# A change to a kernel

A Trainium2 kernel in Tile. Each change is traced through the code before it is run; then its result is given, and at the end why.

## The inputs

From the reference program:

~~~python
D_MODEL = 1024
BATCH = 1
SEQ = 256
DEPTH = 1
MIX_WIDTH = D_MODEL
HEAD_DIM = 64
SWA_Q_HEADS = 8
SWA_KV_HEADS = 2
SWA_GROUP = SWA_Q_HEADS // SWA_KV_HEADS
WINDOW = 128
BLOCK = 128
DIFF_HEADS = 4
DIFF_VDIM = 2 * HEAD_DIM
Q_BLOCK = 128
SWA_Q_COLS = SWA_Q_HEADS * HEAD_DIM
SWA_KV_COLS = SWA_KV_HEADS * HEAD_DIM
DIFF_QK_COLS = DIFF_HEADS * 2 * HEAD_DIM
DIFF_V_COLS = DIFF_HEADS * DIFF_VDIM
IN_COLS = SWA_Q_COLS + 2 * SWA_KV_COLS + 2 * DIFF_QK_COLS + DIFF_V_COLS
SWA_OUT = SWA_Q_HEADS * HEAD_DIM
DIFF_OUT = DIFF_HEADS * DIFF_VDIM
MEM_LEN = 256
CROSS_HEADS = 4
CROSS_HEAD_DIM = D_MODEL // CROSS_HEADS
D_FF = 4 * D_MODEL
ROPE_THETA = 10000.0
NORM_EPS = 1e-5
DEPTH_2 = 2
D_FF_2 = 2816
N_EVEN = (DEPTH_2 + 1) // 2
N_ODD = DEPTH_2 // 2
N_ADA = 9
EPS = 1e-6
NEG_INF = -1e30
CONV_WIDTH = 512
CONV_GROUPS = 8
CONV_TAPS = 3
MLA_HEADS = 8
MLA_NOPE = 64
MLA_ROPE = 32
MLA_V = 64
Q_LORA = 256
KV_LORA = 128
HY_IN = 3 * CONV_WIDTH + Q_LORA + KV_LORA + MLA_ROPE
def setup_inputs(seed=0):
    out = dict(first_inputs(seed))
    for name, value in second_inputs(seed + 1).items():
        if name != "x":
            out[name + "_2"] = value
    return out
def setup_inputs(seed=0):
    import zlib
    import numpy as np
    out = dict(_drawn_inputs(seed))
    spreads = {}
    factors = {'g_mix': 3.006,
     'sinks': 7.919,
     'lambda_q1': 3.711,
     'lambda_k2': 8.0,
     'g_diff': 4.324,
     'g_cross': 8.0,
     'g_mem': 8.0,
     'g_mlp': 3.185,
     'g_final': 2.747,
     'norm_g_2': 5.022,
     'final_g_2': 8.43,
     'hy_q_norm_2': 60.353,
     'hy_kv_norm_2': 64.0,
     'nsa_cmp_pe_2': 57.976,
     'nsa_gate_b_2': 64.0,
     'nsa_cmp_w1_2': 3.115}
    for name, (base, spread) in spreads.items():
        noise = np.random.default_rng([zlib.crc32(name.encode()), seed]).standard_normal(out[name].shape)
        drawn = base * np.exp(spread * noise) if base else spread * noise
        out[name] = __import__('jax').numpy.asarray(drawn.astype(out[name].dtype))
    for name, factor in factors.items():
        out[name] = (out[name] * factor).astype(out[name].dtype)
    return out
~~~

## The kernel

This version passes the check below. Parts that the changes do not touch are left out, as marked.

~~~python
import math
from collections import deque
from contextlib import ExitStack
import numpy as np
import concourse.bass as bass
import concourse.tile as tile
from concourse import mybir
import concourse._compat as _compat
def _warn_once_fixed(msg, *args, **kwargs):
    pass
_compat.warn_once_per_call_stack = _warn_once_fixed
_compat.log.warn_once_per_call_stack = _warn_once_fixed
F = mybir.dt.float32
R = mybir.dt.float32r
B16 = mybir.dt.bfloat16
I32 = mybir.dt.int32
AF = mybir.ActivationFunctionType
OP = mybir.AluOpType
AX = mybir.AxisListType
P = 128
S = 256
D = 1024
KD = D // P
DFF1 = 4096
DFF2 = 2816
NEG = -1e30
# ... lines 27 to 32 stand in the diff
def _units(seq):
    T, _, n = seq.shape
    per = 2048 // n
    assert T % per == 0
    u = seq.reshape(T // per, per, P, n).transpose(0, 2, 1, 3)
    return np.ascontiguousarray(u).reshape(T // per, P, per * n)
def pack_pairs(w):
    t = _tiles(w)
    K, M = t.shape[:2]
# ... lines 42 to 46 left out
def pack_rows(w, kk):
    K, M = w.shape
# ... lines 49 to 90 left out
    parts = [w[:, 1536:1920], z(64), w[:, 1920:1952], z(32)]
# ... lines 92 to 113 left out
    col = [cols(g("c_2")[0])]
# ... lines 115 to 125 left out
    row = np.concatenate([g("sinks")[0], g("lambda_q1")[0], g("lambda_k1")[0],
                          g("lambda_q2")[0], g("lambda_k2")[0], g("nsa_gate_b_2")[0]])
# ... lines 128 to 130 left out
def constants():
    p = np.arange(P)
    eye = np.eye(P, dtype=np.float32)
# ... lines 134 to 159 left out
    parts = [eye, perm64, permM, kz,
# ... lines 161 to 165 left out
        self.at, o = {}, 0
# ... lines 167 to 170 left out
COLP = Slices([("c", 8), ("g_mix", 8), ("g_cross", 8), ("g_mem", 8), ("g_mlp", 8), ("g_final", 8),
               ("final_g", 8), ("norm_g", 48), ("ada_b", 144), ("conv", 12), ("q_norm", 2),
               ("kv_norm", 1), ("g_diff", 1), ("pe", 32), ("w2k", 128), ("w2v", 128)])
ROWP = Slices([("sinks", 8), ("lq1", 64), ("lk1", 64), ("lq2", 64), ("lk2", 64), ("gate_b", 48)])
CST = Slices([("eye", 128), ("perm64", 128), ("permM", 128), ("kz", 32),
# ... lines 176 to 182 stand in the diff
        if j >= len(b) or (i < len(a) and i * len(b) <= j * len(a)):
# ... lines 184 to 189 left out
class Kernel:
    def __init__(self, tc, ctx, dram, out):
        self.tc, self.nc, self.dram, self.out = tc, tc.nc, dram, out
# ... lines 193 to 200 left out
    def g(self, name, dt=F, shape=None):
        return self.gp.tile(shape or [P, S], dt, name=name, tag="g")
    def w(self, name, shape, dt=F, tag=None, bufs=2):
        return self.work.tile(shape, dt, name=name, tag=tag or name, bufs=bufs)
    def t(self, name, shape=None, dt=F):
        return self.work.tile(shape or [P, S], dt, name=name, tag="t", bufs=9)
    def c(self, name, shape, dt=F):
        return self.const.tile(shape, dt, name=name, tag=name)
    def ps(self, name, shape, tag, bufs=2, dt=F):
        return self.psum.tile(shape, dt, name=name, tag=tag, bufs=bufs)
    def act(self, out, in_, func=AF.Copy, **k):
        return self.nc.scalar.activation(out, in_, func, **k)
# ... lines 213 to 218 left out
    def split(self, hi, lo, src):
        self.act(hi, src)
        self.nc.vector.tensor_tensor(lo, src, hi.bitcast(F), OP.subtract)
    def mm(self, out, lhsT, rhs, start=True, stop=True):
        self.nc.tensor.matmul(out, lhsT, rhs, start=start, stop=stop, skip_group_check=True)
    def mm3(self, out, w, x, start, stop, swap=False):
# ... lines 225 to 227 left out
            prod = [(xh, wh), (xh, wl), (xl, wh)]
# ... lines 229 to 295 stand in the diff
        total = npairs * kc * 2
        for s0 in range(0, total, sub_tiles):
            def fn(hi, lo, s0=s0):
                for t in range(s0, s0 + sub_tiles):
# ... lines 300 to 302 left out
                        state["ps"] = self.ps("mm", [P, 2, S], "mm")
# ... lines 304 to 312 left out
    def singles(self, name, x, kc, evac, nm=8):
        steps, state = [], {}
        for s0 in range(0, nm * kc, 8):
# ... lines 316 to 319 left out
                        state["ps"] = self.ps("mm", [P, S], "mm")
# ... lines 321 to 328 left out
    def rowsteps(self, name, x, width, evac, unit0=0, nk=8, kk=4, sub_k=2):
        steps, state = [], {}
        for k0 in range(0, nk, sub_k):
            def fn(hi, lo, k0=k0):
                if k0 == 0:
                    state["ps"] = [self.ps("mm", [P, 512], "mm") for _ in range(2)]
                for k in range(k0, k0 + sub_k):
                    o = (k - k0) * width
                    for tb in range(2):
                        t = slice(tb * P, tb * P + P)
                        self.mm3(state["ps"][tb][:, :width], (hi[:, o:o + width], lo[:, o:o + width]),
                                 (x[0](k)[:, t], x[1](k)[:, t]), start=k == 0, stop=k == nk - 1, swap=True)
                if k0 + sub_k == nk:
                    for tb in range(2):
                        evac(tb, state["ps"][tb])
# ... lines 344 to 412 stand in the diff
        return steps
    def h_alloc(self):
        hi = self.work.tile([P, KD, S], R, name="hhi", tag="hhi", bufs=1)
        lo = self.work.tile([P, KD, S], R, name="hlo", tag="hlo", bufs=1)
        self.h = (hi, lo)
    def h_dst(self):
        def dst(c):
            if c == 0:
                self.h_alloc()
            return self.h[0][:, c, :], self.h[1][:, c, :]
        return dst
    def h_src(self):
        return (lambda k: self.h[0][:, k, :], lambda k: self.h[1][:, k, :])
    def take(self, n):
        out = []
        while self.fill and (n > 0 or self.fill[0].unit is None):
            s = self.fill.popleft()
            out.append(s)
            if s.unit is not None:
                n -= 1
        return out
    def take_all(self, r):
        out = []
        while self.fill and self.fill[0].tag <= r:
            out.append(self.fill.popleft())
        return out
    def ada_steps(self, l):
        st = {}
        steps = []
        M = self.M[l]
        def unit(u):
            def fn(raw):
                if u == 0:
# ... lines 446 to 467 stand in the diff
                        self.nc.vector.tensor_add(
                            M[:, s, 4 * jh:4 * jh + 4], tp[:, :, 32 * g + r],
                            self.ada_b[:, l, s, 4 * jh:4 * jh + 4])
                for s in (2 * r, 2 * r + 1):
# ... lines 472 to 475 left out
                    elif s in (2, 8):
                        self.nc.vector.tensor_scalar(M[:, s, :], M[:, s, :], 0.5, None, op0=OP.mult)
            return fn
        for u in range(36):
            s = Step(unit(u), (f"ada{l}", u), raw=True)
            s.tag = 10 * l + min(u // 8, 4)
            steps.append(s)
# ... lines 483 to 488 stand in the diff
        ps = self.ps("sc", [P, 3, P], tag)
        if mask == "caus":
            self.mm(ps[:, 0:3:2, :], self.identb, self.mask[:, 0:3:2, :], start=True, stop=False)
        else:
            self.mm(ps, self.identb, self.mask, start=True, stop=False)
        self.mm(ps[:, 0, :], q[:, :P], kz[:, :P], start=False, stop=True)
        self.mm(ps[:, 1:3, :], q[:, P:], kz, start=False, stop=True)
        return ps
    def softmax(self, ps, sink=None, factor=None):
# ... lines 498 to 522 left out
        ps = self.ps("pT", [P, 3, P], "T")
# ... lines 524 to 531 left out
    def rope(self, ps, C, Sn, perm, scale):
        raw = self.t("ra")
        self.act(raw, ps)
        def fin(outs):
# ... lines 536 to 545 left out
    def split_out(self, ps, name, scale=None):
        hi, lo = self.g(name + "h", R), self.g(name + "l", R)
# ... lines 548 to 557 left out
        return t
# ... lines 559 to 569 stand in the diff
        self.kzm, self.cadd, self.cmul = k("kz"), k("cadd"), k("cmul")
        self.inv, self.sgn = k("inv"), k("sgn")
        self.norm_g = self.col("norm_g").rearrange("p (l s c) -> p l s c", l=2, s=3)
        self.ada_b = self.col("ada_b").rearrange("p (l s c) -> p l s c", l=2, s=9)
        self.mods = [self.c(f"M{l}", [P, 9, 8]) for l in range(2)]
        self.ones = self.c("ones", [P, P])
        nc.vector.memset(self.ones, 1.0)
        self.eps = {}
        for e in (1e-5, 1e-6):
# ... lines 579 to 606 stand in the diff
        two_pi = 2 * math.pi
# ... lines 608 to 614 left out
        for n in range(2):
            pos = self.t("posf")
# ... lines 617 to 628 left out
            self.act(kf, ang, AF.Abs)
# ... lines 630 to 635 stand in the diff
        d = self.w("lam", [P, 2], bufs=1)
        for n in range(2):
            t = self.w("lamt", [P, 64], bufs=1)
            nc.vector.tensor_mul(t, self.row(f"lq{n + 1}"), self.row(f"lk{n + 1}"))
            nc.vector.tensor_reduce(d[:, n:n + 1], t, AX.X, OP.add)
        self.act(d, d, AF.Exp)
        self.lam = self.c("lamc", [P, 1])
        nc.vector.tensor_sub(self.lam, d[:, 0:1], d[:, 1:2])
# ... lines 644 to 654 stand in the diff
        def mdst(c):
# ... lines 656 to 663 stand in the diff
        C = lambda: self.tab[0]
# ... lines 665 to 674 left out
        def fin_in(pr):
            def fn():
                al = slice(0, P)
                if pr == 0:
                    kz[0], kz[1] = self.zeroed("kz0", 0), self.zeroed("kz1", 1)
                    pend.pop((0, 0))([(slice(0, 64), kz[0]), (slice(64, P), kz[1])])
                    tp = self.ps("vaT", [P, 2, P], "T")
# ... lines 682 to 701 left out
        ins = self.pairs("w_in", h, KD, evac_in, npairs=7)
# ... lines 703 to 716 left out
        def sS(hd):
            def fn():
                j, kv = hd % 4, hd // 4
                ps = self.scores(qr[j], kz[kv], mask="swa")
                p, r = self.softmax(ps, sink=hd)
                self.scale_p(p, r)
                sw[hd] = p
            return Step(fn)
        def sT(hd):
            def fn():
                sw[hd] = self.transp(sw[hd])
            return Step(fn)
        def sP(hd, j, kv):
            def fn():
                if kv == 0:
                    sw["o"] = self.ps("o", [P, S], "O", bufs=1)
                v = lambda tb: va[0][:, tb * P + 64 * kv:tb * P + 64 * kv + 64]
                self.pv(sw["o"][64 * kv:64 * kv + 64, :], v(0), v(1), sw.pop(hd))
                if kv == 1:
                    o[j] = self.split_out(sw["o"], "o")
# ... lines 737 to 749 stand in the diff
        steps += msteps
        steps += merge(seq[cut:], att)
# ... lines 752 to 768 left out
            def fn():
                df[hd] = self.transp(df[hd])
# ... lines 771 to 800 left out
            def fn():
                tp = self.ps("odT", [P, 2, P], "T")
                od = dall["o"][hd]
                for tb in range(2):
                    nc.tensor.transpose(tp[:, tb, :], od[:, tb * P:tb * P + P], self.eye)
                o[4 + hd] = self.split_out(tp.rearrange("p a b -> p (a b)"), "o", scale=self.gd)
# ... lines 807 to 824 left out
        def evac_cv(half):
            def fn(tb, ps):
                for n in range(2):
                    t = cv[tb, 2 * half + n] = self.g("cv")
                    self.copy(t, ps[:, n * S:(n + 1) * S])
            return fn
        csteps = self.pairs("w_ck", hms, KD, evac_ck, npairs=4)
# ... lines 832 to 851 stand in the diff
                t = cq[2 * pr + m] = self.g("cq")
                self.act(t, ps[:, m, :], AF.Copy, scale=1.0 / 16)
        cqs = self.pairs("w_cq", h, KD, evac_cq, npairs=4)
# ... lines 855 to 870 left out
        def xT(hd):
            def fn():
                tp = self.ps("pT", [P, 2, S], "T")
# ... lines 874 to 882 left out
            def fn():
                t = xa.pop(hd)
                for dc in range(2):
                    ps = self.ps("o", [P, S], "O", bufs=1)
                    for n in range(2):
                        self.mm(ps, cv[n, hd][:, dc * P:dc * P + P], t[n], start=n == 0, stop=n == 1)
                    o[2 * hd + dc] = self.split_out(ps, "o")
            return Step(fn)
        xatt = []
        for n in range(4 + 2):
            if n < 4:
                xatt += [xS(n, 0), xS(n, 1)]
            if 1 <= n < 5:
                xatt += [xT(n - 1)]
            if 2 <= n:
                xatt += [xP(n - 2)]
# ... lines 899 to 906 stand in the diff
                t = self.t("ft")
# ... lines 908 to 910 left out
                self.split(gh, gl, t)
                gg[2 * pr + m] = (gh, gl)
# ... lines 913 to 942 stand in the diff
            self.act(s, ps[:, 0, :], AF.Silu)
            nc.vector.tensor_mul(s, ps[:, 1, :], s)
            gh, gl = self.g("gh", R), self.g("gl", R)
# ... lines 946 to 959 stand in the diff
        pend, q, kz, v = {}, {}, {}, {}
        tab = lambda: self.tab[1]
        def evac_z(pr, ps):
            for m in range(2):
                i = 2 * pr + m
                src = ps[:, m, :]
                if i < 3:
# ... lines 967 to 975 stand in the diff
                    c, b = divmod(i - 4, 3)
                    if b == 0:
                        t = z["u"] = self.t("cu")
                        self.act(t, src)
                    elif b == 1:
# ... lines 981 to 983 left out
                    else:
# ... lines 985 to 991 left out
                        hi, lo = self.g("yh", R), self.g("yl", R)
                        self.split(hi, lo, a)
                        y[c] = (hi, lo)
        zs = self.pairs("hy_in", h, KD, evac_z, npairs=8)
        def kr_fin():
            t = z["kr"] = self.g("krr")
            pend.pop("kr")([(slice(0, P), t)])
        def qdst(c):
            cqn[c] = (self.g("cqh", R), self.g("cql", R))
            return cqn[c]
# ... lines 1002 to 1013 stand in the diff
                pend[2 * pr + m] = self.rope(ps[:, m, :], *tab(), self.permM, scale)
        def fin_q(pr):
            def fn():
                for m in range(2):
                    t = q[2 * pr + m] = self.g("q")
                    pend.pop(2 * pr + m)([(slice(0, P), t)])
# ... lines 1020 to 1030 left out
                ps = self.ps("mm", [P, 512], "mm")
# ... lines 1032 to 1039 left out
        at, sw = [], {}
        def mS(hd):
            def fn():
                ps = self.scores(q[hd], kz[hd])
                p, r = self.softmax(ps)
                self.scale_p(p, r)
                sw[hd] = p
            return Step(fn)
        def mT(hd):
            def fn():
                sw[hd] = self.transp(sw[hd])
            return Step(fn)
        def mP(hd):
            def fn():
                e = hd % 2
                if e == 0:
                    sw["o"] = self.ps("o", [P, S], "O", bufs=1)
                vv = lambda tb: v[tb][hd // 4][:, (hd % 4) * 64:(hd % 4) * 64 + 64]
                self.pv(sw["o"][64 * e:64 * e + 64, :], vv(0), vv(1), sw.pop(hd))
# ... lines 1059 to 1074 stand in the diff
        out = []
        for n, s in enumerate(ss):
# ... lines 1077 to 1079 left out
    def nsa(self):
# ... lines 1081 to 1088 stand in the diff
        def evac_in(pr, ps):
            if pr == 0:
                for m in range(2):
                    t = kb[m] = [self.g("kb"), self.g("kb")]
                    src = ps[:, m, :]
# ... lines 1094 to 1107 left out
        ins = self.pairs("nsa_in", h, KD, evac_in, npairs=6)
        gate = {}
# ... lines 1110 to 1196 left out
        def cT(half):
            def fn():
                s = cmp.pop(("p", half))
                tp = self.ps("cT", [P, 2, P], "T")
                for tb in range(2):
                    nc.tensor.transpose(tp[:, tb, :], s[:, tb].rearrange("p j n -> p (j n)"), self.eye)
                t = cmp["pT", half] = self.g("cpT")
                self.copy(t, tp.rearrange("p a b -> p (a b)"))
# ... lines 1205 to 1207 left out
            def fn():
                ps = self.scores(q[j], kz[b, g])
                gv = gate["g"].rearrange("p t (h b) -> p t h b", b=3)
                p, r = self.softmax(ps, factor=gv[:, :, 8 * g + j, 1 + b])
                self.scale_p(p, r)
                sw[j, g, b] = p
            return Step(fn)
        def nT(j, g, b):
            def fn():
                sw[j, g, b] = self.transp(sw[j, g, b])
            return Step(fn)
        def nP(j, g, b):
            def fn():
                if g == 0 and b == 0:
                    ps = sw["o"] = self.ps("o", [P, S], "O", bufs=1)
                    self.mm(ps, cmp["v"][j % 4 // 2][:, j % 2, :], cmp["pT", j // 4], start=True, stop=False)
                v = lambda tb: vt[tb][:, b * P + 64 * g:b * P + 64 * g + 64]
                self.pv(sw["o"][64 * g:64 * g + 64, :], v(0), v(1), sw.pop((j, g, b)), start=False, stop=b == 1)
                if g == 1 and b == 1:
                    o[j] = self.split_out(sw["o"], "o")
# ... lines 1228 to 1291 stand in the diff
        k = Kernel(tc, ctx, dram, out)
        ctx.enter_context(tc.manual_schedule())
        k.build()
def kernel(**inputs):
# ... lines 1296 to 1299 left out
    dram = {}
    for n, a in arrays.items():
        dram[n] = nc.dram_tensor(n, a.shape, mybir.dt.from_np(a.dtype), kind="ExternalInput").ap()
# ... lines 1303 to 1308 left out
~~~

## The check

Each version is built for the chip and then run in the instruction-level simulator with its race detector on. The run must end, and the outputs must be finite and agree with the reference within bounds. A version can fail by a data race, a semaphore race, a deadlock, NaN or inf, wrong values, a read of memory that it has not written, or a refusal by the build. The simulator fills memory that was never written with NaN and refuses most reads of bytes that still belong to an earlier tile. Tile gives a tile its slot at its first write; tiles of one tag take their slots in the order in which the code first writes them, while other ready work may be reordered; a deadlock over slots is found when the kernel is built. The race detector takes semaphore waits and drains, with what follows from them, as order. Queue order serves between TensorE's matmuls and transposes, except in the row-tile case below; on another engine it does not order a compute instruction's write after an earlier compute instruction's read, whatever the distance. It also counts as data races, when nothing orders them, two engines on one PSUM bank and 32-partition quadrant, reads included; two matmuls from different row tiles of one tiling mode into one bank and quadrant; and two Pool instructions in which different Q7 cores both read or both write the same 16 partitions, the cores being counted from each operand's start partition. A wait on an engine's compute instruction covers its earlier compute instructions. Most reads of SBUF or PSUM bytes last written under another tensor's name are refused, padding included.

## Change 1, to the kernel above

~~~diff
--- before.py
+++ after.py
@@ -27,6 +27,7 @@
 RAW_BUFS = 5
 SPLIT_BUFS = 5
 SPLIT_AHEAD = 3
+LEAD = 2
 def _tiles(w):
     K, M = w.shape
     return w.reshape(K // P, P, M // P, P).transpose(0, 2, 1, 3)
@@ -176,7 +177,7 @@
               ("cadd", 32), ("cmul", 32), ("inv", 2), ("sgn", 2)])
 class Step:
     def __init__(self, fn, unit=None, sub=None, raw=False):
-        self.fn, self.unit, self.sub, self.raw = fn, unit, sub, raw
+        self.fn, self.unit, self.sub, self.raw, self.late = fn, unit, sub, raw, 0
 def merge(a, b):
     out, i, j = [], 0, 0
     while i < len(a) or j < len(b):
@@ -229,67 +230,67 @@
         for n, (l, r) in enumerate(prod):
             self.mm(out, l, r, start=start and n == 0, stop=stop and n == 2)
     def stream_init(self, steps):
-        self.order, seen = [], None
+        entries, seen, nreg = [], None, 0
         for s in steps:
             if s.unit is not None and s.unit != seen:
-                self.order.append((s.unit, s.raw, []))
+                entries.append([(nreg + LEAD, 0) if s.raw else (nreg, 1), s.unit, s.raw, []])
+                nreg += not s.raw
                 seen = s.unit
             if s.sub is not None:
-                self.order[-1][2].append(s.sub)
+                entries[-1][3].append(s.sub)
+        self.order = sorted(range(len(entries)), key=lambda e: entries[e][0])
+        self.entries = entries
         self.live, self.raws, self.next_dma = 0, {}, 0
-        self.subs = [(u, n, len(o[2])) for u, o in enumerate(self.order) for n in range(len(o[2]))]
-        self.next_split, self.cur = 0, -1
+        self.subs = [(e, n, len(x[3])) for e, x in enumerate(entries) for n in range(len(x[3]))]
+        self.next_split = 0
         self.parts = {}
-    def issue(self):
-        while self.live < RAW_BUFS and self.next_dma < len(self.order):
-            (name, idx), raw, subs = self.order[self.next_dma]
+    def issue(self, upto=RAW_BUFS):
+        while self.live < upto and self.next_dma < len(self.order):
+            e = self.order[self.next_dma]
+            name, idx = self.entries[e][1]
             src = self.dram[name]
             n = src.shape[-1]
             t = self.rawp.tile([P, 2048], F, name="raw", tag="raw")
-            self.nc.sync.dma_start(t[:, :n], src[idx] if len(src.shape) == 3 else src)
-            self.raws[self.next_dma] = t
+            self.nc.sync.dma_start(t[:, :n], src[idx])
+            self.raws[e] = t
             self.next_dma += 1
             self.live += 1
     def pump(self, must):
-        upto = must + SPLIT_AHEAD
-        while self.next_split <= upto and self.next_split < len(self.subs):
-            u, n, cnt = self.subs[self.next_split]
+        while self.next_split <= must + SPLIT_AHEAD and self.next_split < len(self.subs):
+            e, n, cnt = self.subs[self.next_split]
             self.issue()
-            if u >= self.next_dma:
+            if e not in self.raws:
                 assert self.next_split > must
                 break
-            a, b = self.order[u][2][n]
-            src = self.raws[u][:, a:b]
+            a, b = self.entries[e][3][n]
             hi = self.hp.tile([P, 1024], R, name="whi", tag="whi")
             lo = self.hp.tile([P, 1024], R, name="wlo", tag="wlo")
-            self.split(hi[:, :b - a], lo[:, :b - a], src)
+            self.split(hi[:, :b - a], lo[:, :b - a], self.raws[e][:, a:b])
             self.parts[self.next_split] = (hi, lo)
             if n == cnt - 1:
-                del self.raws[u]
+                del self.raws[e]
                 self.live -= 1
             self.next_split += 1
             self.issue()
     def run(self, steps):
         self.stream_init(steps)
-        self.issue()
-        u, seen, s_i = -1, None, -1
+        e, seen, s_i = -1, None, -1
         for s in steps:
             if s.unit is not None and s.unit != seen:
-                u += 1
+                e += 1
                 seen = s.unit
             if s.raw:
                 self.issue()
-                s.fn(self.raws.pop(u))
+                s.fn(self.raws.pop(e))
                 self.live -= 1
                 self.issue()
             elif s.sub is not None:
                 s_i += 1
                 self.pump(s_i)
-                hi, lo = self.parts.pop(s_i)
-                s.fn(hi, lo)
+                s.fn(*self.parts.pop(s_i))
             else:
                 s.fn()
-        assert u == len(self.order) - 1
+        assert e == len(self.entries) - 1
     def pairs(self, name, x, kc, evac, unit0=0, npairs=None):
         steps, state = [], {}
         sub_tiles = 8
@@ -344,69 +345,105 @@
             u, r = divmod(k0, kk)
             steps.append(Step(fn, (name, unit0 + u), (r * width, (r + sub_k) * width)))
         return steps
-    def norm_part(self, st, c, n, xc):
-        sq = self.t("sq")
-        self.act(sq, xc, AF.Square)
-        if n == 1:
-            st["last"] = sq
-        elif c == 0:
-            st["acc"] = sq
-        elif c < n - 1:
-            acc = self.t("acc")
-            self.nc.vector.tensor_add(acc, st["acc"], sq)
-            st["acc"] = acc
-        else:
-            st["last"] = sq
+    def norm_part(self, st, c, n, xc, gain):
+        nc = self.nc
+        if c == max(0, n - 3):
+            nc.scalar.preload_act_table(AF.Sqrt)
+        gains = st.get("two")
+        for key in ("", "2") if gains else ("",):
+            sq = self.t("sq")
+            if key:
+                self.act(sq, xc, AF.Square, scale=gains(c))
+            else:
+                self.act(sq, xc, AF.Square)
+            if c == n - 1:
+                st["last" + key] = sq
+            elif c == 0:
+                st["acc" + key] = sq
+            else:
+                acc = self.t("acc")
+                nc.vector.tensor_add(acc, st["acc" + key], sq)
+                st["acc" + key] = acc
+        if gains:
+            return
+        xg = self.g("xg")
+        nc.gpsimd.tensor_scalar(xg, xc, gain(c), None, op0=OP.mult)
+        st.setdefault("xg", []).append(xg)
     def norm_sum(self, st, width, eps):
         nc = self.nc
-        nc.scalar.preload_act_table(AF.Sqrt)
-        ps = self.ps("ssum", [P, 2], "O", bufs=1)
-        src = [x for x in (st.get("acc"), st["last"]) if x is not None]
-        first = True
-        for n, sq in enumerate(src):
+        two = "two" in st
+        ps = self.ps("ssum", [P, 4], "O", bufs=1)
+        order = [(k, o) for k in ("acc", "last") for o in ((0, 1) if two else (0,))
+                 if k + ("2" if o else "") in st]
+        for n, (k, o) in enumerate(order):
+            sq = st[k + ("2" if o else "")]
             for tb in range(2):
-                self.mm(ps[:, tb:tb + 1], sq[:, tb * P:tb * P + P], self.ones[:, :1], start=first,
-                        stop=n == len(src) - 1)
-                first = False
-        sd = self.w("sd", [P, 2])
-        self.act(sd, ps, AF.Sqrt, scale=1.0 / width, bias=self.eps[eps])
-        rr = self.w("rr", [P, 2])
-        nc.vector.reciprocal(rr, sd)
-        dg = self.t("dg")
-        for tb in range(2):
-            nc.vector.tensor_scalar(dg[:, tb * P:tb * P + P], self.eye, rr[:, tb:tb + 1], None, op0=OP.mult)
-        st["dg"] = dg
-        return st
+                self.mm(ps[:, 2 * o + tb:2 * o + tb + 1], sq[:, tb * P:tb * P + P], self.ones[:, :1],
+                        start=n == 0 and tb == 0, stop=k == "last")
+        def inverse(src, e, name):
+            sd = self.w("sd", [P, 2])
+            self.act(sd, src, AF.Sqrt, scale=1.0 / width, bias=self.eps[e])
+            rr = self.w(name, [P, 2])
+            nc.vector.reciprocal(rr, sd)
+            return rr
+        def diag(rr):
+            dg = self.t("dg")
+            for tb in range(2):
+                nc.vector.tensor_scalar(dg[:, tb * P:tb * P + P], self.eye, rr[:, tb:tb + 1], None, op0=OP.mult)
+            return dg
+        rr = inverse(ps[:, 0:2], eps, "rr")
+        if two:
+            v = self.w("v2", [P, 2])
+            nc.vector.tensor_mul(v, rr, rr)
+            nc.vector.tensor_tensor(v, ps[:, 2:4], v, OP.mult)
+            r2 = inverse(v, 1e-6, "rr2")
+            nc.vector.tensor_mul(r2, r2, rr)
+            st["dg"] = diag(r2)
+            st["dg1"] = diag(rr)
+        else:
+            st["dg"] = diag(rr)
     def norm_bc(self, st):
         rb = self.ps("rb", [P, S], "S")
         self.mm(rb, self.ones, st["dg"])
         st["rb"] = rb
-    def norm_apply(self, st, c, xc, gain, shift, hi, lo):
+    def norm_apply(self, st, n, shift, dst):
         nc = self.nc
-        t = self.t("nt")
-        nc.vector.scalar_tensor_tensor(t, xc, gain, st["rb"], op0=OP.mult, op1=OP.mult)
-        if shift is None:
-            self.split(hi, lo, t)
-        else:
-            self.act(hi, t, AF.Identity, bias=shift)
-            nc.vector.scalar_tensor_tensor(lo, t, shift, hi.bitcast(F), op0=OP.add, op1=OP.subtract)
-    def norm_steps(self, st, x, n, width, eps, gain, shift, dst, fill=(1, 1, 1), part=False, table=None):
+        lo_of = []
+        for c in range(n):
+            t = self.t("nt")
+            if "two" in st:
+                nc.vector.scalar_tensor_tensor(t, self.x[:, c, :], st["gain"](c), st["rb"],
+                                               op0=OP.mult, op1=OP.mult)
+            else:
+                nc.vector.tensor_tensor(t, st["xg"][c], st["rb"], OP.mult)
+            hi, lo = dst(c)
+            if shift is None:
+                self.act(hi, t)
+                lo_of.append((nc.vector.tensor_tensor, (lo, t, hi.bitcast(F), OP.subtract), {}))
+            else:
+                sh = shift(c)
+                self.act(hi, t, AF.Identity, bias=sh)
+                lo_of.append((nc.vector.scalar_tensor_tensor, (lo, t, sh, hi.bitcast(F)),
+                              dict(op0=OP.add, op1=OP.subtract)))
+            if c:
+                f, a, k = lo_of[c - 1]
+                f(*a, **k)
+        f, a, k = lo_of[-1]
+        f(*a, **k)
+    def norm_steps(self, st, n, width, eps, shift, dst, fill=(1, 1, 1), part=None, table=None, after=None):
         steps = []
         if part:
-            def f0():
-                for c in range(n):
-                    self.norm_part(st, c, n, x(c))
-            steps.append(Step(f0))
+            steps.append(Step(part))
         steps += self.take(fill[0])
         steps.append(Step(lambda: self.norm_sum(st, width, eps)))
         steps += self.take(fill[1])
         def f2():
             self.norm_bc(st)
+            self.norm_apply(st, n, shift, dst)
             if table is not None:
                 self.nc.scalar.preload_act_table(table)
-            for c in range(n):
-                hi, lo = dst(c)
-                self.norm_apply(st, c, x(c), gain(c), shift(c) if shift else None, hi, lo)
+            if after is not None:
+                after()
             st.clear()
         steps.append(Step(f2))
         steps += self.take(fill[2])
@@ -446,22 +483,29 @@
                     st["ps"] = self.ps("ada", [P, 512], "ada", bufs=1)
                 for b in range(4):
                     if u < 32:
-                        r, k, g = u // 8, u % 8, b
-                    else:
-                        r, k, g = 4, 2 * (u - 32) + b // 2, b % 2
-                    self.mm(st["ps"][32 * g:32 * g + 32, :], self.Z[:, k, 31 - r:63 - r],
-                            raw[:, b * 512:(b + 1) * 512], start=u == 0,
-                            stop=u == (35 if g < 2 else 31))
+                        r, k, w = u // 8, u % 8, 512
+                        self.mm(st["ps"][32 * b:32 * b + 32, :], self.Z[:, k, 31 - r:63 - r],
+                                raw[:, b * 512:(b + 1) * 512], start=u == 0, stop=u == 31)
+                        continue
+                    for kk in range(2):
+                        k = 2 * (u - 32) + kk
+                        self.mm(st["ps"][32 * b:32 * b + 32, :256], self.Z[:, k, 27:59],
+                                raw[:, kk * 1024 + b * 256:kk * 1024 + (b + 1) * 256], start=False, stop=u == 35)
             return fn
         def post(r):
             def fn():
+                M.have.update((2 * r, 2 * r + 1))
                 sb = self.w("adasb", [P, 512], tag="big", bufs=1)
                 self.act(sb, st["ps"])
                 tp = self.ps("adat", [P, 4, P], "T")
                 for c in range(4):
                     self.nc.tensor.transpose(tp[:, c, :], sb[:, c * P:(c + 1) * P], self.eye)
+                if r == 4:
+                    for g in range(4):
+                        self.nc.vector.tensor_add(M[:, 8, 2 * g:2 * g + 2], tp[:, 0:2, 32 * g + 4],
+                                                  self.ada_b[:, l, 8, 2 * g:2 * g + 2])
                 for s in (2 * r, 2 * r + 1):
-                    if s > 8:
+                    if s >= 8:
                         continue
                     for jh in range(2):
                         g = (2 * s + jh) % 4
@@ -483,6 +527,7 @@
             if u % 8 == 7 or u == 35:
                 s = Step(post(min(u // 8, 4)))
                 s.tag = 10 * l + min(u // 8, 4)
+                s.late = 2
                 steps.append(s)
         return steps
     def scores(self, q, kz, tag="S", mask="caus"):
@@ -559,11 +604,15 @@
     def load_consts(self):
         nc = self.nc
         colp = self.c("colp", [P, COLP.size])
-        nc.sync.dma_start(colp, self.dram["colp"])
         cst = self.c("cst", [P, CST.size])
+        self.x = self.c("x", [P, KD, S])
+        for c in range(0, KD, 2):
+            nc.sync.dma_start(self.x[:, c:c + 2, :], self.dram["xT"][:, c:c + 2, :])
+            if c == 0:
+                nc.sync.dma_start(colp, self.dram["colp"])
         nc.sync.dma_start(cst, self.dram["cst"])
-        self.x = self.c("x", [P, KD, S])
-        nc.sync.dma_start(self.x, self.dram["xT"])
+        self.issue(1)
+        self.late_loads()
         self.col = lambda n: colp[:, COLP.at[n][0]:COLP.at[n][1]]
         k = lambda n: cst[:, CST.at[n][0]:CST.at[n][1]]
         self.eye, self.perm64, self.permM = k("eye"), k("perm64"), k("permM")
@@ -579,28 +628,33 @@
             t = self.c(f"eps{e}", [P, 1])
             nc.vector.memset(t, e)
             self.eps[e] = t
-        self.Z = self.c("Z", [P, 8, 63])
-        nc.gpsimd.memset(self.Z, 0.0)
-        self.act(self.Z[:, :, 31], self.col("c"), AF.Silu)
-        self.identb = self.c("identb", [P, P], B16)
-        nc.vector.tensor_copy(self.identb, self.eye)
-    def late_consts(self):
+    def late_loads(self):
         nc = self.nc
         rowp = self.c("rowp", [P, ROWP.size])
+        self.posi = self.w("posi", [P, 2, S], I32, tag="big", bufs=1)
+        nc.sync.dma_start(self.posi, self.dram["pos"])
         nc.sync.dma_start(rowp, self.dram["rowp"])
         self.row = lambda n: rowp[:, ROWP.at[n][0]:ROWP.at[n][1]]
-        self.posi = self.w("posi", [P, 2, S], I32, tag="big", bufs=1)
-        nc.sync.dma_start(self.posi, self.dram["pos"])
-        mv = self.c("maskvz", [P, 7, P], B16)
-        mvf = mv.rearrange("p a b -> p (a b)")
+        self.issue(2)
+        self.mtmp = []
         for n, e in ((0, 384), (384, 640), (640, 896)):
             t = self.w("mtmp", [P, 384], tag="p", bufs=4)
             nc.sync.dma_start(t[:, :e - n], self.dram["cstb"][:, n:e])
-            nc.gpsimd.tensor_copy(mvf[:, n:e], t[:, :e - n])
-        self.mask, self.vzm = mv[:, 0:3, :], mv[:, 3:7, :]
+            self.mtmp.append((t, n, e))
+        self.issue(4)
         self.mem = [self.g(f"mem{c}") for c in range(KD)]
         for c in range(KD):
             nc.sync.dma_start(self.mem[c], self.dram["memT"][:, c, :])
+        self.issue()
+    def late_consts(self):
+        nc = self.nc
+        mv = self.c("maskvz", [P, 7, P], B16)
+        mvf = mv.rearrange("p a b -> p (a b)")
+        for t, n, e in self.mtmp:
+            nc.gpsimd.tensor_copy(mvf[:, n:e], t[:, :e - n])
+        self.mask, self.vzm = mv[:, 0:3, :], mv[:, 3:7, :]
+        self.identb = self.c("identb", [P, P], B16)
+        nc.gpsimd.tensor_copy(self.identb, self.eye)
     def rope_tables(self):
         nc = self.nc
         self.tab = []
@@ -630,6 +684,9 @@
             self.act(cs, kf, AF.Sin, scale=-1.0, bias=hpi)
             nc.vector.tensor_scalar(sn, sn, self.sgn[:, n:n + 1], None, op0=OP.mult)
             self.tab.append((cs, sn))
+        self.Z = self.c("Z", [P, 8, 63])
+        nc.gpsimd.memset(self.Z, 0.0)
+        self.act(self.Z[:, :, 31], self.col("c"), AF.Silu)
         self.sinks = self.row("sinks")
         self.nsinks = self.c("nsinks", [P, 8])
         nc.vector.tensor_scalar(self.nsinks, self.sinks, -1.0, None, op0=OP.mult)
@@ -644,11 +701,15 @@
         nc.vector.tensor_scalar(self.lam, self.lam, 0.8 - 0.6, None, op0=OP.add)
     def first_block(self):
         nc = self.nc
-        steps = [Step(self.load_consts), Step(self.late_consts)]
+        steps = [Step(self.load_consts)]
         st = {}
         xs = lambda c: self.x[:, c, :]
         gcol = lambda n: (lambda c: self.col(n)[:, c:c + 1])
-        steps += self.norm_steps(st, xs, KD, D, 1e-5, gcol("g_mix"), None, self.h_dst(), fill=(5, 1, 1), part=True)
+        def first_part():
+            for c in range(KD):
+                self.norm_part(st, c, KD, xs(c), gcol("g_mix"))
+        steps += self.norm_steps(st, KD, D, 1e-5, None, self.h_dst(), fill=(0, 0, 0), part=first_part)
+        steps.append(Step(self.late_consts))
         steps.append(Step(self.rope_tables))
         h = self.h_src()
         hm = {}
@@ -656,8 +717,10 @@
             hm[c] = (self.g(f"hmh{c}", R), self.g(f"hml{c}", R))
             return hm[c]
         stm = {}
-        msteps = self.norm_steps(stm, lambda c: self.mem[c], KD, D, 1e-5, gcol("g_mem"), None, mdst,
-                                 fill=(0, 0, 0), part=True, table=AF.Exp)
+        def mem_part():
+            for c in range(KD):
+                self.norm_part(stm, c, KD, self.mem[c], gcol("g_mem"))
+        msteps = self.norm_steps(stm, KD, D, 1e-5, None, mdst, fill=(0, 0, 0), part=mem_part, table=AF.Exp)
         hms = (lambda k: hm[k][0], lambda k: hm[k][1])
         qr, kz, va, qd, kd, vd = {}, {}, {}, {}, {}, {}
         pend = {}
@@ -737,13 +800,13 @@
             return Step(fn)
         heads = [(j, kv) for j in range(4) for kv in range(2)]
         att = []
-        for n in range(8 + 3):
+        for n in range(8 + 4):
             if n < 8:
                 att.append(sS(heads[n][0] + 4 * heads[n][1]))
-            if 1 <= n < 9:
-                att.append(sT(heads[n - 1][0] + 4 * heads[n - 1][1]))
-            if 3 <= n:
-                j, kv = heads[n - 3]
+            if 2 <= n < 10:
+                att.append(sT(heads[n - 2][0] + 4 * heads[n - 2][1]))
+            if 4 <= n:
+                j, kv = heads[n - 4]
                 att.append(sP(j + 4 * kv, j, kv))
         cut = 3 * 3
         steps += seq[:cut]
@@ -832,20 +895,19 @@
         for half in range(2):
             csteps += self.rowsteps("w_cv", hms, 512, evac_cv(half), unit0=2 * half)
         steps += merge(csteps, datt)
-        def residual(st, gain=None):
+        def residual(st, gate, gain):
             def evac(m, ps):
                 xc = self.x[:, m, :]
-                if gain is None:
+                if gate is None:
                     nc.vector.tensor_add(xc, ps, xc)
                 else:
-                    nc.vector.scalar_tensor_tensor(xc, ps, gain(m), xc, op0=OP.mult, op1=OP.add)
-                self.norm_part(st, m, KD, xc)
+                    nc.vector.scalar_tensor_tensor(xc, ps, gate(m), xc, op0=OP.mult, op1=OP.add)
+                self.norm_part(st, m, KD, xc, gain)
             return evac
         self.residual = residual
         osrc = (lambda k: o[k][0], lambda k: o[k][1])
-        steps += self.singles("w_out", osrc, KD, residual(st))
-        steps += self.norm_steps(st, xs, KD, D, 1e-5, gcol("g_cross"), None, self.h_dst(), fill=(1, 1, 2),
-                                 table=AF.Exp)
+        steps += self.singles("w_out", osrc, KD, residual(st, None, gcol("g_cross")))
+        steps += self.norm_steps(st, KD, D, 1e-5, None, self.h_dst(), fill=(1, 1, 2), table=AF.Exp)
         cq = {}
         def evac_cq(pr, ps):
             for m in range(2):
@@ -899,8 +961,8 @@
         steps += cqs[:4]
         steps += merge(cqs[4:], xatt[:2])
         steps += merge(xatt[2:], self.take(8))
-        steps += self.singles("w_co", osrc, KD, residual(st))
-        steps += self.norm_steps(st, xs, KD, D, 1e-5, gcol("g_mlp"), None, self.h_dst(), fill=(1, 1, 2))
+        steps += self.singles("w_co", osrc, KD, residual(st, None, gcol("g_mlp")))
+        steps += self.norm_steps(st, KD, D, 1e-5, None, self.h_dst(), fill=(1, 1, 2))
         gg = {}
         def evac_up(pr, ps):
             for m in range(2):
@@ -913,30 +975,35 @@
         gsrc = (lambda k: gg[k][0], lambda k: gg[k][1])
         self.gg, self.gsrc = gg, gsrc
         mlp = self.pairs("w_up", h, KD, evac_up, npairs=16)
-        mlp += self.singles("w_down", gsrc, 32, residual(st))
+        M = self.M[0]
+        def two():
+            st["two"] = gcol("g_final")
+            g2 = self.c("g2", [P, KD])
+            nc.vector.tensor_mul(g2, self.col("g_final"), M[:, 1, :])
+            st["gain"] = lambda c: g2[:, c:c + 1]
         rest = self.take_all(4)
-        steps += merge(mlp[:56], rest) + mlp[56:]
-        steps += self.take(1)
-        steps.append(Step(lambda: self.norm_sum(st, D, 1e-5)))
-        steps += self.take(1)
-        def fin():
-            self.norm_bc(st)
-            rb = st["rb"]
-            st.clear()
+        steps += merge(mlp, rest)
+        steps.append(Step(two))
+        steps += self.singles("w_down", gsrc, 32, residual(st, None, None))
+        self.st = st
+        def keep_x():
+            rb = self.ps("rb1", [P, S], "S")
+            self.mm(rb, self.ones, st["dg1"])
             for c in range(KD):
                 nc.vector.scalar_tensor_tensor(xs(c), xs(c), self.col("g_final")[:, c:c + 1], rb,
                                                op0=OP.mult, op1=OP.mult)
-                self.norm_part(st, c, KD, xs(c))
-        steps.append(Step(fin))
-        self.st = st
+        self.keep_x = keep_x
         return steps
     def ff(self, l, f, fill):
         st, nc = self.st, self.nc
         M = self.M[l]
         s0 = 0 if f == 0 else 6
         xs = lambda c: self.x[:, c, :]
-        steps = self.norm_steps(st, xs, KD, D, 1e-6, lambda c: M[:, s0 + 1, c:c + 1],
-                                lambda c: M[:, s0, c:c + 1], self.h_dst(), fill=fill, table=AF.Silu)
+        first = (l, f) == (0, 0)
+        steps = self.norm_steps(st, KD, D, 1e-5 if first else 1e-6, lambda c: M[:, s0, c:c + 1], self.h_dst(),
+                                fill=fill, table=AF.Silu, after=self.keep_x if first else None)
+        nxt = {(0, 0): lambda c: self.M[0][:, 4, c:c + 1], (0, 1): lambda c: self.M[1][:, 1, c:c + 1],
+               (1, 0): lambda c: self.M[1][:, 4, c:c + 1], (1, 1): lambda c: self.col("final_g")[:, c:c + 1]}[l, f]
         gg = self.gg
         def evac(pr, ps):
             s = self.t("ft")
@@ -946,14 +1013,14 @@
             self.split(gh, gl, s)
             gg[pr] = (gh, gl)
         steps += self.pairs(f"w13_{l}{f}", self.h_src(), KD, evac, npairs=22)
-        steps += self.singles(f"w2_{l}{f}", self.gsrc, 22, self.residual(st, lambda m: M[:, s0 + 2, m:m + 1]))
+        steps += self.singles(f"w2_{l}{f}", self.gsrc, 22, self.residual(st, lambda m: M[:, s0 + 2, m:m + 1], nxt))
         return steps
     def hybrid(self):
         st, nc = self.st, self.nc
         M = self.M[0]
         xs = lambda c: self.x[:, c, :]
-        steps = self.norm_steps(st, xs, KD, D, 1e-6, lambda c: M[:, 4, c:c + 1], lambda c: M[:, 3, c:c + 1],
-                                self.h_dst(), fill=(1, 1, 2), table=AF.Exp)
+        steps = self.norm_steps(st, KD, D, 1e-6, lambda c: M[:, 3, c:c + 1], self.h_dst(), fill=(1, 1, 2),
+                                table=AF.Exp)
         h = self.h_src()
         z, y, cqn, ckvn = {}, {}, {}, {}
         stq, stk = {}, {}
@@ -967,9 +1034,9 @@
                     t = z[i] = self.g("z")
                     self.act(t, src)
                     if i < 2:
-                        self.norm_part(stq, i, 2, t)
+                        self.norm_part(stq, i, 2, t, lambda c: self.col("q_norm")[:, c:c + 1])
                     else:
-                        self.norm_part(stk, 0, 1, t)
+                        self.norm_part(stk, 0, 1, t, lambda c: self.col("kv_norm"))
                 elif i == 3:
                     pend["kr"] = self.rope(src, *tab(), self.permM, 1.0)
                 else:
@@ -1002,12 +1069,10 @@
         def kdst(c):
             ckvn[c] = (self.g("ckh", R), self.g("ckl", R))
             return ckvn[c]
-        nq = self.norm_steps(stq, lambda c: z[c], 2, 256, 1e-6, lambda c: self.col("q_norm")[:, c:c + 1], None,
-                             qdst, fill=(0, 0, 0))
-        nk = self.norm_steps(stk, lambda c: z[2], 1, 128, 1e-6, lambda c: self.col("kv_norm")[:, c:c + 1], None,
-                             kdst, fill=(0, 0, 0), table=AF.Exp)
+        nq = self.norm_steps(stq, 2, 256, 1e-6, None, qdst, fill=(0, 0, 0))
+        nk = self.norm_steps(stk, 1, 128, 1e-6, None, kdst, fill=(0, 0, 0), table=AF.Exp)
         steps += zs[:4]
-        steps += zs[4:5] + [nq[0], nk[0], Step(kr_fin)] + zs[5:6] + [nq[1], nk[1]]
+        steps += zs[4:5] + [nq[0], nk[0], Step(kr_fin)] + zs[5:6] + [nq[1], nk[1]] + self.take(2)
         scale = 96 ** -0.5
         def evac_q(pr, ps):
             for m in range(2):
@@ -1059,16 +1124,16 @@
                 if e == 1:
                     y[4 + hd // 2] = self.split_out(sw["o"], "o")
             return Step(fn)
-        for n in range(8 + 3):
+        for n in range(8 + 4):
             if n < 8:
                 at.append(mS(n))
-            if 1 <= n < 9:
-                at.append(mT(n - 1))
-            if 3 <= n:
-                at.append(mP(n - 3))
-        steps += merge(at, zs[8:])
+            if 2 <= n < 10:
+                at.append(mT(n - 2))
+            if 4 <= n:
+                at.append(mP(n - 4))
+        steps += merge(at, merge(zs[8:], self.take(6)))
         ysrc = (lambda k: y[k][0], lambda k: y[k][1])
-        steps += self.singles("hy_out", ysrc, KD, self.residual(st, lambda m: M[:, 5, m:m + 1]))
+        steps += self.singles("hy_out", ysrc, KD, self.residual(st, lambda m: M[:, 5, m:m + 1], lambda c: M[:, 7, c:c + 1]))
         return steps
     def uq_steps(self, qsrc, evac_q, fin_q):
         ss = self.pairs("hy_uq", qsrc, 2, evac_q, npairs=4)
@@ -1081,8 +1146,8 @@
         st, nc = self.st, self.nc
         M = self.M[1]
         xs = lambda c: self.x[:, c, :]
-        steps = self.norm_steps(st, xs, KD, D, 1e-6, lambda c: M[:, 4, c:c + 1], lambda c: M[:, 3, c:c + 1],
-                                self.h_dst(), fill=(1, 1, 2), table=AF.Silu)
+        steps = self.norm_steps(st, KD, D, 1e-6, lambda c: M[:, 3, c:c + 1], self.h_dst(), fill=(1, 1, 2),
+                                table=AF.Silu)
         h = self.h_src()
         kb, kz, q, vt, o = {}, {}, {}, {}, {}
         cmp = {}
@@ -1228,64 +1293,69 @@
             return Step(fn)
         items = [(j, g, b) for j in range(8) for b in range(2) for g in range(2)]
         att = []
-        for n in range(len(items) + 3):
+        for n in range(len(items) + 4):
+            if n == len(items) // 2:
+                half = len(att)
             if n < len(items):
                 att.append(nS(*items[n]))
-            if 1 <= n < len(items) + 1:
-                att.append(nT(*items[n - 1]))
-            if n == 1:
-                att.append(cS(0))
-            if n == 2:
-                att.append(cT(0))
-            if n == 17:
-                att.append(cS(1))
-            if n == 18:
-                att.append(cT(1))
-            if 3 <= n:
-                att.append(nP(*items[n - 3]))
+            if 2 <= n < len(items) + 2:
+                att.append(nT(*items[n - 2]))
+            if n in (1, 17):
+                att.append(cS(n // 17))
+            if n in (3, 19):
+                att.append(cT(n // 17))
+            if 4 <= n:
+                att.append(nP(*items[n - 4]))
         steps += ins[:2] + [cmp1(0), cmp1(1)] + ins[2:4] + [cmp2(0), cmp2(1)] + vs
         steps += [Step(lambda: nc.scalar.preload_act_table(AF.Exp))]
         steps += ins[4:8]
-        steps += merge(ins[8:12], att[:34]) + merge(att[34:], self.take_all(13))
+        steps += merge(ins[8:12], att[:half]) + merge(att[half:], self.take_all(13))
         osrc = (lambda k: o[k][0], lambda k: o[k][1])
-        steps += self.singles("nsa_out", osrc, KD, self.residual(st, lambda m: M[:, 5, m:m + 1]))
+        steps += self.singles("nsa_out", osrc, KD, self.residual(st, lambda m: M[:, 5, m:m + 1], lambda c: M[:, 7, c:c + 1]))
         return steps
     def finish(self):
         st, nc = self.st, self.nc
         steps = [Step(lambda: self.norm_sum(st, D, 1e-6))]
         def fn():
             self.norm_bc(st)
-            for c in range(KD):
-                t = self.g("y")
-                nc.vector.scalar_tensor_tensor(t, self.x[:, c, :], self.col("final_g")[:, c:c + 1], st["rb"],
-                                               op0=OP.mult, op1=OP.mult)
-                nc.sync.dma_start(self.out[:, c, :], t)
+            for c in range(0, KD, 2):
+                for n in (c, c + 1):
+                    nc.vector.tensor_tensor(self.x[:, n, :], st["xg"][n], st["rb"], OP.mult)
+                nc.sync.dma_start(self.out[:, c:c + 2, :], self.x[:, c:c + 2, :])
         steps.append(Step(fn))
         return steps
     def build(self):
-        self.M = [None, None]
-        a0 = lambda: self.ada_steps(0)
+        self.M = [LazyM(self, 0), LazyM(self, 1)]
         self.fill = deque()
-        self.M = [LazyM(self, 0), LazyM(self, 1)]
         for l in range(2):
             self.fill.extend(self.ada_steps(l))
         steps = self.first_block()
-        steps += self.ff(0, 0, (2, 2, 3))
+        steps += self.ff(0, 0, (1, 1, 2))
         steps += self.hybrid()
         steps += self.ff(0, 1, (1, 1, 2))
-        rest = self.take_all(12)
-        n = len(steps)
-        steps = steps[:n - 60] + merge(steps[n - 60:n - 8], rest) + steps[n - 8:]
-        steps += self.ff(1, 0, (1, 1, 1))
+        steps += self.ff(1, 0, (1, 1, 2))
         steps += self.nsa()
         steps += self.ff(1, 1, (1, 1, 2))
-        steps += self.take(100)
+        assert not self.fill
         steps += self.finish()
-        self.run(steps)
+        self.run(postpone(steps))
+def postpone(steps):
+    out, held = [], []
+    for s in steps:
+        if s.late:
+            held.append([s.late, s])
+            continue
+        out.append(s)
+        for h in held:
+            h[0] -= 1.0 if s.sub is not None else 0.0 if s.raw else 0.34
+        out += [h[1] for h in held if h[0] <= 0]
+        held = [h for h in held if h[0] > 0]
+    return out + [h[1] for h in held]
 class LazyM:
     def __init__(self, k, l):
-        self.k, self.l = k, l
+        self.k, self.l, self.have = k, l, set()
     def __getitem__(self, i):
+        assert i[1] in self.have, ("modulation row not there yet", self.l, i[1])
         return self.k.mods[self.l][i]
 def emit(tc, dram, out):
     with ExitStack() as ctx:
~~~

### Trace

1. The hunks in order:
 - `LEAD` and `Step.late` are new.
 - `stream_init/issue/pump/run` reorder the weight DMAs on tag "raw" (5 slots).
 - `norm_*` gains "xg" tiles (tag "g"), Square sums on tag "t", "ssum" `[P, 4]` in tag "O", and a fused double norm ("two").
 - Ada units 32..35 use four column groups of 256, and `post` gets row 8 and `late = 2`.
 - Constants load in a new order; `Z` and `identb` move.
 - `first_block`, `ff`, `hybrid` and `nsa` pass the next gain into `residual`, and the attention lags grow to 2 and 4.
 - `finish` writes into `x`; `build` adds `postpone`; `LazyM` asserts `have`.

2. DMA order. A raw unit met after k regular units has key `(k + 2, 0)`; regular unit j has `(j, 1)`. Can `self.raws.pop(e)` miss? At that raw step, the undone entries sorted ahead of it are at most regulars k and k+1, since earlier raws have run. That is 2 live, and `self.issue()` fills to 5, so the raw is loaded. For regular k, the raws ahead have nreg at most k-2 and have already run, so `assert self.next_split > must` is not hit. Three consecutive raws fill 2+3 slots, and each pop issues another. A slot is reused only after `live` drops, when its readers are already written out, so no cycle forms. `src[idx]` now presumes three-dimensional arrays: `_units` returns three dimensions, but the other packers are left out.

3. Ada rows. `Z[:, k, 27:59]` puts column 31 at index 4, so row 4 of each 32-row group. The old code read unit 32+ as k-major blocks of 1024, and `kk*1024 + b*256` reads the same layout. Group b gets columns 256b..256b+255; `tp[:, 0:2, 32*g+4]` gives chunks 2g and 2g+1 for `M[:, 8, 2g:2g+2]`. Columns 256..511 of row 4 are unused. `start` occurs only at u == 0 on each quadrant, with all 512 columns and 32 rows written. The Trainium skill's PSUM page says a start clears the bank's bits on the written quadrants and sets those of the elements it writes, so later matmuls add. The later `s in (2, 8)` scaling loop is separate from the new `continue`.

4. `postpone`. A held post loses 1 per sub step, 0.34 per plain step and 0 per raw. Does layer 1's u == 0 claim the single "ada" buffer before layer 0's post(4) is emitted? `take_all(4)` is merged into 32 `w_up` steps, and `two` plus 32 `w_down` steps follow, so post(4) lands there, before any layer 1 unit. Rows read late stay valid because later units add zeros to them.

5. `have` asserts for layer 1. Units taken: `ff(0,0)` 4, the hybrid norm 4 (to u = 7, post 0), then 2 and 6 (to u = 15, post 1), `ff(0,1)` 4 (20), `ff(1,0)` 4 (24, post 2), the `nsa` norm 4 (28), `take_all(13)` to 32 with post 3, and `ff(1,1)` 4 to 36. `assert not self.fill` therefore holds. `ff(0,1)` reads M[1] row 1 after post 0. `ff(1,0)` reads row 4 in `w2`, and post 2 follows two `w13` sub steps.

6. The tight case is `nsa_out`, whose first evacuation reads row 7. Att has 32+32+2+2+32 = 100 steps. Before n = 16 there are 16+14+2+12 = 44, so att[half:] has 56. The rest has 5 entries; post 3 (j = 4) is taken when 5i > 224, so i = 45, with 11 att steps left. Six of them bring 2 to -0.04, so the post is emitted before `nsa_out`. The assert closes by five steps.

7. The fused norm. `two` runs after the `w_up` norm cleared `st`, and row 1 is there since post 0 was taken before. The sums are x² in columns 0:2 and (xg)² in 2:4. The first matmul alone has `start`; the other columns find clear bits and overwrite. `v = rr²·sum2`, then `r2 = rr/sqrt(v/width + 1e-6)`, and `g2 = g_final·M[1]`: this is algebraically the two norms. `keep_x` runs as `after`, past `norm_apply`'s reads of x and before `st.clear()`, so `dg1` exists. The multiply of `ps[:, 2:4]` has one PSUM input, which is legal on VectorE.

8. xg on GpSimd: `xc`, the gain and `xg` are all SBUF, all start at partition 0, and no PSUM is touched. Gains: `w_out` passes g_cross, `w_co` g_mlp, `ff(0,0)` row 4, hybrid row 7, and `ff(1,1)` final_g. Each matches the next norm's scale. In `hybrid`, stk has n = 1: `c == n - 1` gives only "last", and `start` still falls on n == 0, tb == 0.

9. Slots. Tag "g": `w_down` already holds 64 gh/gl tiles and takes no xg. The `w2` phases hold 44 + 8. In the memory norm, each mem tile is freed as its xg is made, so its peak does not grow. Tag "t" (9): the double norm holds two accumulators, two lasts and then two dg, six in all; `norm_apply` adds two or three nt after the sums are released. The 9 slots suffice.

10. Tag "p" has 4 slots. With transposes two behind, S(n) leaves p(n-2), p(n-1) and p(n) live: 3. In `nsa`, cS at n = 1 and cT at n = 3 might add one: at nS(3) the live set is p1, p2, p3 and the compressed tile, 4 at most if it uses one of that tag. The tag line for cS is left out. Transposed tiles live from T(n-2) to P(n-4): 3, as with the old lags.

11. Constants. `Z` is written in `rope_tables`; the first norm's fill is (0,0,0), and take(0) returns nothing while u0 heads the list, so no ada matmul precedes it. `identb`, `mask` and `vzm` come in `late_consts`, ahead of the first `scores`. The first `norm_sum` needs only `eye`, `ones` and `eps`, which `load_consts` writes. The three `mtmp` tiles fit "p", and `posi` leaves "big" before `adasb`.

12. `finish` overwrites x chunks from xg and stores pairs. Each xg was computed earlier, and the stores follow both writes as a data dependency that Tile orders.

13. Weighing: no fault is found. The riskiest accesses are row 7 in `nsa_out`, closed by the 11 remaining att steps, and the raw pops, closed by the keys. Residual doubt lies in the left-out cS tag and the packers' dimensions. The forecast is a pass.

Verdict before the run: it passes the check (chance of passing: 83 in 100).

### Result

The version passed the check.

## Why change 1 passed

A near version read memory that it had not written, or went out of bounds:

~~~text
RuntimeError: Attempt to read data for sbuf tensor M1_121 (id: 28) accessed memory that's uninitialized
~~~

From that version to this one:

~~~diff
--- before.py
+++ after.py
@@ -495,4 +495,5 @@
         def post(r):
             def fn():
+                M.have.update((2 * r, 2 * r + 1))
                 sb = self.w("adasb", [P, 512], tag="big", bufs=1)
                 self.act(sb, st["ps"])
@@ -1072,5 +1073,5 @@
         nk = self.norm_steps(stk, 1, 128, 1e-6, None, kdst, fill=(0, 0, 0), table=AF.Exp)
         steps += zs[:4]
-        steps += zs[4:5] + [nq[0], nk[0], Step(kr_fin)] + zs[5:6] + [nq[1], nk[1]]
+        steps += zs[4:5] + [nq[0], nk[0], Step(kr_fin)] + zs[5:6] + [nq[1], nk[1]] + self.take(2)
         scale = 96 ** -0.5
         def evac_q(pr, ps):
@@ -1131,5 +1132,5 @@
             if 4 <= n:
                 at.append(mP(n - 4))
-        steps += merge(at, zs[8:])
+        steps += merge(at, merge(zs[8:], self.take(6)))
         ysrc = (lambda k: y[k][0], lambda k: y[k][1])
         steps += self.singles("hy_out", ysrc, KD, self.residual(st, lambda m: M[:, 5, m:m + 1], lambda c: M[:, 7, c:c + 1]))
@@ -1346,14 +1347,14 @@
             continue
         out.append(s)
-        if s.sub is not None:
-            for h in held:
-                h[0] -= 1
-            out += [h[1] for h in held if h[0] == 0]
-            held = [h for h in held if h[0] > 0]
+        for h in held:
+            h[0] -= 1.0 if s.sub is not None else 0.0 if s.raw else 0.34
+        out += [h[1] for h in held if h[0] <= 0]
+        held = [h for h in held if h[0] > 0]
     return out + [h[1] for h in held]
 class LazyM:
     def __init__(self, k, l):
-        self.k, self.l = k, l
+        self.k, self.l, self.have = k, l, set()
     def __getitem__(self, i):
+        assert i[1] in self.have, ("modulation row not there yet", self.l, i[1])
         return self.k.mods[self.l][i]
 def emit(tc, dram, out):
~~~

Layer 1's modulation rows are filled piecemeal by ada units taken from `self.fill`, while the new code reads the gain rows (1, 4 and 7) a phase earlier: `residual` now passes the next norm's gain, so `ff(1,0)` reads `M[1]` row 4 during its `w2` evacuations. Row 4 comes from post 2, which follows unit 23.

With `self.take(2)` and `merge(zs[8:], self.take(6))` in `hybrid`, the units taken are 4, 8, 10, 16, then 20 after the `ff(0,1)` norm and 24 after the `ff(1,0)` norm. Post 2 is therefore emitted after two `w13` sub steps, before `w2`.

The near version lacks those eight units: only 16 are taken by then, post 2 is not emitted, and the row is unwritten. The message names `M1_121` but no row; row 4 is likely, as the earliest such read in program order.

The old `postpone` would also have left row 7 late: it counted sub steps only, and `nsa_out`'s first sub step already evacuates. Counting 0.34 per plain step releases post 3 six attention steps after it is taken, with five left. The `have` assert turns a missing row into a build error. The rule, that the bytes of `M1` must here be written before they are read, comes from the message.

On a chip. No chip run of this version is shown, and a pass in the simulator leaves that open.

The trace in hindsight. No step of it fails. Steps 5 and 6 decided it: 4, 8, 16, 20, 24, 28, 32 and 36 units recount correctly, as do 100 attention steps, 44 before the half, 56 after it, and 11 left when post 3 is taken, of which six are used. Step 5 named the row 4 read that likely broke the near version, and step 6 the row 7 read that its `postpone` would also have left late. The pass settles for the simulator the doubts of steps 10 and 2: the tag of the `cS` tile and the dimensions that the left-out packers give. Both had rested on lines left out.

To carry over. When a gain is read a phase earlier from rows that interleaved background units fill, count the units taken before each new read, and the steps by which the writing step is postponed, down to the first evacuation that uses the row.
